# A change to a kernel

A Trainium2 kernel in Tile. Each change is traced through the code before it is run; then its result is given, and at the end why.

## The inputs

From the reference program:

~~~python
D_MODEL = 1024
BATCH = 1
SEQ = 128
DEPTH = 1
DEC_BATCH = 1
DEC_SEQ = 1024
PAST_LEN = 128
GRID_W = 64
RWKV_WIDTH = D_MODEL // 2
HEAD_SIZE = 64
RWKV_HEADS = RWKV_WIDTH // HEAD_SIZE
CONV_WIDTH = D_MODEL - RWKV_WIDTH
CONV_GROUPS = 8
DECAY_LORA = 64
AAA_LORA = 64
GATE_LORA = 128
D_FF = 4 * D_MODEL
RWKV_SPLITS = (RWKV_WIDTH, RWKV_WIDTH, RWKV_WIDTH, DECAY_LORA, DECAY_LORA, AAA_LORA, AAA_LORA, GATE_LORA)
RWKV_OFFSETS = [int(o) for o in np.cumsum(RWKV_SPLITS)[:-1]]
RWKV_COLS = int(sum(RWKV_SPLITS))
IN_COLS = RWKV_COLS + 3 * CONV_WIDTH
NORM_EPS = 1e-6
GN_EPS = HEAD_SIZE * 1e-5
kernel_name = "hybrid_rwkv7_shortconv_diffusion_step"
_first_inputs = setup_inputs
_narrow_inputs = setup_inputs
~~~

The reference program's inputs, by name, type and shape:

~~~text
x_prompt: float32 [1, 128, 1024]
x_sample: float32 [1, 1024, 1024]
c: float32 [1, 1024]
state_rwkv_fwd: float32 [1, 1, 8, 64, 64]
state_rwkv_bwd: float32 [1, 1, 8, 64, 64]
c_ctx: float32 [1024]
w_mod: float32 [1, 1024, 6144]
b_mod: float32 [1, 6144]
norm1_g: float32 [1, 1024]
w_in: float32 [1, 1024, 3456]
mu_shift: float32 [1, 1920]
w0_f: float32 [1, 512]
w_w2_f: float32 [1, 64, 512]
w0_b: float32 [1, 512]
w_w2_b: float32 [1, 64, 512]
a0_f: float32 [1, 512]
w_a2_f: float32 [1, 64, 512]
a0_b: float32 [1, 512]
w_a2_b: float32 [1, 64, 512]
w_g2: float32 [1, 128, 512]
k_k: float32 [1, 512]
k_a: float32 [1, 512]
r_k: float32 [1, 8, 64]
ln_x_w: float32 [1, 512]
ln_x_b: float32 [1, 512]
conv_w: float32 [1, 3, 512]
conv_gain: float32 [1, 512]
w_out: float32 [1, 1024, 1024]
norm2_g: float32 [1, 1024]
w_ff1: float32 [1, 1024, 4096]
w_ff2: float32 [1, 4096, 1024]
final_g: float32 [1024]
~~~

## The kernel

This version passes the check below. Parts that the changes do not touch are left out, as marked.

~~~python
from contextlib import ExitStack
import concourse.bass as bass
import concourse.tile as tile
from concourse import mybir
from concourse._compat import with_exitstack
F32 = mybir.dt.float32
F32R = mybir.dt.float32r
F16 = mybir.dt.float16
AF = mybir.ActivationFunctionType
ALU = mybir.AluOpType
PSUM = bass.MemoryType.PSUM
DRAM = bass.MemoryType.DRAM
D = 1024
KD = D // 128
NT = 1152
TT = NT // 128
C = 64
NCH = NT // C
DFF = 4096
KAPPA = 0.6065306597126334
NN = 3
NW = NT // NN
class Order:
    HOP = {("pe", "dve"): 205.0, ("pe", "act"): 205.0, ("dve", "pe"): 170.0, ("act", "pe"): 185.0,
           ("act", "dve"): 150.0, ("dve", "act"): 130.0, ("act", "pool"): 170.0, ("pool", "dve"): 80.0,
           ("dve", "pool"): 150.0, ("pool", "act"): 110.0, ("pool", "pe"): 150.0}
    SLACK = 60.0
    LOAD = 1290.0
    TICK, COLUMNS = 10240.0 / 3, 3000.0
    class Task:
        def __init__(self, od, prio, gen, need=1):
            self.gen, self.prio, self.need = gen, prio, need
            self.ops, self.cond, self.ready, self.eager = [], None, None, False
            self.at = 0.0
            od.count += 1
            self.n = od.count
    def __init__(self):
        self.free = {"pe": 0.0, "dve": 0.0, "act": 0.0, "pool": 0.0, "dma": 0.0}
        self.log = {}
        self.columns = {}
        self.table = None
        self.sub = 0.0
        self.cur = None
        self.count = 0
        self.tasks = []
        self.banks, self.refs, self.held = {}, {}, set()
    @staticmethod
    def box(ap):
        st = ap.ap[0][0]
        p0, f0 = (ap.offset // st, ap.offset % st) if st else (0, ap.offset)
        f1 = f0 + sum((n - 1) * s for s, n in ap.ap[1:]) + 1
        return ap.tensor.name, p0, p0 + ap.ap[0][1], f0, f1
    def room(self, ap):
        b = self.box(ap)
        return (b[0], 0, 128, 0, 1 << 20) if b[0] in self.banks else b
    def start(self, eng, bi, bo, pe=None):
        t = 0.0
        if pe:
            t = self.sub + pe[1] * (1 if self.warm(self.sub) else 2)
        for wr, bs in ((False, bi), (True, bo)):
            for nm, p0, p1, f0, f1 in bs:
                for q0, q1, g0, g1, te_, en, w in self.log.get(nm, ()):
                    if (wr or w or nm in self.banks) and p0 < q1 and q0 < p1 and f0 < g1 and g0 < f1 and en != eng:
                        t = max(t, te_ + self.HOP.get((en, eng), 70.0))
        return t
    def emit(self, opts, outs, ins, fn, tail=0.0, pe=None, table=None):
        op = (opts, [self.room(a) for a in outs], [self.room(a) for a in ins], fn, tail, pe, table,
              self.cur is not None and self.cur.eager)
        if self.cur is None:
            return self.issue(op, self.choose(op)[1])
        for b in op[1] + op[2]:
            if b[0] in self.refs:
                self.refs[b[0]] += 1
        self.cur.ops.append(op)
    def post(self, fn):
        if self.cur is None:
            fn()
        else:
            self.cur.ops.append((None, (), (), fn, 0.0, None, None, False))
    def choose(self, op, at=0.0):
        best = None
        for eng, dur in op[0]:
            t = max(self.free[eng], self.start(eng, op[2], op[1], op[5]), at)
            u = max(t, self.free[eng] + self.switch(op))
            if best is None or u + dur < best[2]:
                best = (t if op[7] else u, eng, u + dur)
        return best
    def switch(self, op):
        return self.LOAD if op[6] and op[6] != self.table else 0.0
    def warm(self, t):
        return self.columns.get(int(t / self.TICK) - 1, 0.0) >= self.COLUMNS
    def behind(self, target, grace):
        k = int(self.now / self.TICK)
        return self.columns.get(k, 0.0) < target * (self.now / self.TICK - k) - grace
    def idle(self):
        return not any(t.ops for t in self.tasks)
    def issue(self, op, eng, at=0.0):
        opts, bo, bi, fn, tail, pe, table, _ = op
        t = max(self.free[eng] + self.switch(op), self.start(eng, bi, bo, pe), at)
        self.table = table or self.table
        d = dict(opts)[eng]
        if pe:
            k = int(t / self.TICK)
            if not self.warm(t):
                d *= 2
            self.columns[k] = self.columns.get(k, 0.0) + pe[0]
            self.sub = t + d * (0.5 if pe[2] else 0.0)
        e = self.free[eng] = t + d
        for w, bs in ((False, bi), (True, bo)):
            for nm, p0, p1, f0, f1 in bs:
                l = self.log.setdefault(nm, [])
                l.append((p0, p1, f0, f1, e + tail, eng, w))
                if len(l) > 40:
                    del l[0]
        return fn(eng)
    def last(self, name):
        l = self.log.get(name)
        return max(e[4] for e in l) if l else 0.0
    def free_banks(self):
        return [n for n, r in self.refs.items() if not r and n not in self.held]
    def bank(self):
        fr = self.free_banks()
        assert fr, "no bank left"
        n = min(fr, key=self.last)
        if self.cur is not None:
            self.fresh.append(n)
            self.held.add(n)
        return self.banks[n]
    def wait(self, t):
        self.cur.at = max(self.cur.at, t)
    def spawn(self, *a):
        self.tasks.append(Order.Task(self, *a))
    def advance(self, t):
        self.cur, self.fresh = t, []
        try:
            t.cond = next(t.gen)
        except StopIteration:
            t.gen = None
        self.cur = None
        for n in self.fresh:
            self.held.discard(n)
        t.ready = None
    def run(self, tasks):
        for t in tasks:
            self.spawn(*t)
        self.now = 0.0
        while self.tasks:
            moved = True
            while moved:
                moved = False
                for t in sorted(self.tasks, key=lambda t: (t.prio, t.n)):
                    while True:
                        while t.ops and t.ops[0][0] is None:
                            t.ops.pop(0)[3]()
                            moved = True
                        if t.ops or t.gen is None:
                            break
                        if t.cond is not None and not t.cond():
                            break
                        if len(self.free_banks()) < t.need:
                            break
                        self.advance(t)
                        moved = True
                self.tasks = [t for t in self.tasks if t.ops or t.gen is not None]
            best = None
            for t in self.tasks:
                if not t.ops:
                    continue
                if t.ready is None:
                    t.ready = self.choose(t.ops[0], t.at)
                s, eng, _ = t.ready
                if s < self.free[eng]:
                    t.ready = self.choose(t.ops[0], t.at)
            cand = [t for t in self.tasks if t.ops]
            if not cand:
                assert not self.tasks, "no task can go on"
                break
            f = min(cand, key=lambda t: (t.ready[0], t.prio, t.n))
            s0, eng = f.ready[0], f.ready[1]
            t = min((t for t in cand if t.ready[1] == eng and t.ready[0] <= s0 + self.SLACK),
                    key=lambda t: (t.prio, t.ready[0], t.n))
            r = self.choose(t.ops[0], t.at)
            if r != t.ready:
                t.ready = r
                if r[1] != eng or r[0] > s0 + self.SLACK:
                    continue
            op = t.ops.pop(0)
            for b in op[1] + op[2]:
                if b[0] in self.refs:
                    self.refs[b[0]] -= 1
            self.now = r[0]
            self.issue(op, r[1], t.at)
            t.ready, t.at = None, t.at if t.ops else 0.0
# ... lines 194 to 201 left out
):
    nc = tc.nc
    te, ve, se, ge, sy = nc.tensor, nc.vector, nc.scalar, nc.gpsimd, nc.sync
    od = Order()
    def size(ap):
        n = 1
        for _, c in ap.ap[1:]:
            n *= c
        return n
    def in_psum(ap):
        return ap.space == PSUM
    def aps(*xs):
        return [x for x in xs if isinstance(x, bass.AP)]
    def act(out, in_, func=AF.Copy, **kw):
        x = aps(kw.get("scale"), kw.get("bias"))
        d = (52 if in_psum(in_) else 94) + 47 * len(x) + size(in_) / 1.2
        od.emit([("act", d)], [out] + aps(kw.get("accum_out")), [in_] + x,
                lambda e: se.activation(out=out, in_=in_, func=func, **kw),
                table={AF.Ln: "ln", AF.Exp: "exp", AF.Tanh: "exp"}.get(func))
    def engines(eng, d):
        return [(e, d[e]) for e in ((eng,) if isinstance(eng, str) else eng)]
    ENG = {"dve": ve, "act": se, "pool": ge}
    def tt(out, a, b, op, eng="dve"):
        n = size(out)
        eng = ("dve", "pool") if eng == "any" else eng
        od.emit(engines(eng, {"dve": 69 + n * 1.04, "pool": 150 + n * 2.1}), [out], [a, b],
                lambda e: ENG[e].tensor_tensor(out=out, in0=a, in1=b, op=op))
    def tsc(out, a, s1, op0, s2=None, op1=None, eng="dve"):
        n, x = size(out), aps(s1, s2)
        d = {"dve": 69 + 61 * len(x) + n * (1.04 if in_psum(a) or in_psum(out) else 0.52),
             "pool": 260 + n * 3.4}
        def fn(e):
            if op1 is None:
                return ENG[e].tensor_scalar(out=out, in0=a, scalar1=s1, scalar2=None, op0=op0)
            return ENG[e].tensor_scalar(out=out, in0=a, scalar1=s1, scalar2=s2, op0=op0, op1=op1)
        od.emit(engines(eng, d), [out], [a] + x, fn)
    def stt(out, a, s, b, op0, op1):
        od.emit([("dve", 69 + size(out) * 1.04 + 61 * len(aps(s)))], [out], [a, b] + aps(s),
                lambda e: ve.scalar_tensor_tensor(out=out, in0=a, scalar=s, in1=b, op0=op0, op1=op1))
    def cp(out, in_, eng=("dve", "act")):
        n = size(out)
        d = {"dve": 69 + n * (1.04 if in_psum(in_) else 0.52), "act": (52 if in_psum(in_) else 94) + n / 1.2,
             "pool": 150 + n * 2.1}
        od.emit(engines(eng, d), [out], [in_],
                lambda e: se.activation(out=out, in_=in_, func=AF.Copy) if e == "act"
                else ENG[e].tensor_copy(out=out, in_=in_))
    def mul(out, in_, s):
        n = size(out)
        d = {"dve": 130 + n * (1.04 if in_psum(in_) else 0.52), "act": (99 if in_psum(in_) else 141) + n / 1.2}
        od.emit(engines(("dve", "act"), d), [out], [in_, s],
                lambda e: se.activation(out=out, in_=in_, func=AF.Copy, scale=s) if e == "act"
                else ve.tensor_scalar(out=out, in0=in_, scalar1=s, scalar2=None, op0=ALU.mult))
    def lin(out, in_, s, b, eng=("dve", "act")):
        n = size(out)
        d = {"dve": 191 + n * (1.04 if in_psum(in_) else 0.52), "act": (146 if in_psum(in_) else 188) + n / 1.2}
        od.emit(engines(eng, d), [out], [in_, s, b],
                lambda e: se.activation(out=out, in_=in_, func=AF.Identity, scale=s, bias=b) if e == "act"
                else ve.tensor_scalar(out=out, in0=in_, scalar1=s, scalar2=b, op0=ALU.mult, op1=ALU.add))
    def scan(out, a, b):
        od.emit([("dve", 80 + size(out) * 1.04)], [out], [a, b],
                lambda e: ve.tensor_tensor_scan(out=out, data0=a, data1=b, initial=0.0, op0=ALU.mult, op1=ALU.add))
    def fill(out, v):
        od.emit([("pool", 80 + size(out) * 0.9)], [out], [], lambda e: ge.memset(out, v))
    def pe_op(out, lhsT, rhs, fn):
        n, m = size(rhs), size(lhsT)
        f32 = lhsT.dtype == F32
        ldw = (m / 1.2 if lhsT.dtype != F16 else 20.0) + 5.0
        part = n * (2 if f32 else 1) / 2.4
        d = (part + max(part, ldw) if f32 else max(part, 26.0)) + 2.0
        if f32 and m == 64:
            d = max(80.0, 0.75 * d)
        elif f32 and m == 32:
            d /= 4
        cols = n * m * lhsT.ap[0][1] / 16384.0 * (4 if f32 else 1)
        od.emit([("pe", d)], [out], [lhsT, rhs], fn, 0.0, (cols, ldw, f32))
    def mm(out, lhsT, rhs, start=True, stop=True, **kw):
        pe_op(out, lhsT, rhs, lambda e: te.matmul(out, lhsT=lhsT, rhs=rhs, start=start, stop=stop, **kw))
    def tr(out, in_, identity):
        pe_op(out, in_, identity, lambda e: te.transpose(out=out, in_=in_, identity=identity))
    def dma(out, in_):
        n = size(out) * 4 * out.ap[0][1]
        od.emit([("dma", max(480.0, n / 350.0))], [out], [in_], lambda e: sy.dma_start(out=out, in_=in_), 1900.0)
    def split(src, hi, lo, eng="dve"):
        cp(hi, src)
        tt(lo, src, hi.bitcast(F32), ALU.subtract, eng)
    const = ctx.enter_context(tc.tile_pool(name="const", bufs=1))
    l_pool = ctx.enter_context(ExitStack())
    lp = l_pool.enter_context(tc.tile_pool(name="lora", bufs=1, side="right"))
    dram = ctx.enter_context(tc.tile_pool(name="dram", bufs=1, space=DRAM))
    p1 = ctx.enter_context(tc.tile_pool(name="p1", bufs=1))
    raws = [p1.tile([128, KD, 128], F32, name=f"raw{i}") for i in range(2)]
    w2s = [p1.tile([128, 2, KD, 128], F32R, name=f"w2_{i}") for i in range(2)]
    h_pool = ctx.enter_context(ExitStack())
    hT = h_pool.enter_context(tc.tile_pool(name="hT", bufs=1)).tile([128, 2, KD, NT], F32R, name="hT")
    q_pool = ctx.enter_context(ExitStack())
    hp = q_pool.enter_context(tc.tile_pool(name="hp", bufs=1))
    bon_d = dram.tile([4, 128, NT], F32, name="bon_d")
    qr_d = dram.tile([4, 2, 128, NCH, 2 * C], F32, name="qr_d")
    kb_d = dram.tile([4, 2, 128, NCH, 2 * C], F32, name="kb_d")
    v_d = dram.tile([4, 128, NCH, C], F32, name="v_d")
    o_d = dram.tile([8, 128, NT], F32, name="o_d")
    x1_d = dram.tile([TT, 128, D], F32, name="x1_d")
    gate_d = dram.tile([2, 2, D], F32, name="gate_d")
    def x_rows(i):
        return x_prompt[0] if i == 0 else x_sample[0, (i - 1) * 128:i * 128, :]
    def y_rows(i):
        return y_prompt[0] if i == 0 else y_sample[0, (i - 1) * 128:i * 128, :]
    HALF = ((0, slice(0, 64)), (1, slice(64, 128)))
    psum = ctx.enter_context(ExitStack())
    banks = psum.enter_context(tc.tile_pool(name="banks", bufs=1, space=PSUM))
    psum.enter_context(tc.manual_schedule())
    bank_t = [banks.tile([128, 512], F32, name=f"bank{i}") for i in range(8)]
    for b in bank_t:
        nm = od.box(b)[0]
        od.banks[nm], od.refs[nm] = b, 0
    def ps_get(shape, dt=F32):
        b = od.bank()
        n = 1
        for x in shape[1:]:
            n *= x
        v = (b if dt == F32 else b.bitcast(dt))[:, 0:n]
        if len(shape) == 3:
            v = v.rearrange("p (a b) -> p a b", b=shape[2])
        elif len(shape) == 4:
            v = v.rearrange("p (a b c) -> p a b c", b=shape[2], c=shape[3])
        return v
    def flag(f, *a):
        od.post(lambda: f(*a))
    def mark(d, key, v=True):
        od.post(lambda: d.__setitem__(key, v))
    def count(d, key=0):
        od.post(lambda: d.__setitem__(key, (d.get(key, 0) if isinstance(d, dict) else d[key]) + 1))
    def hold(ps):
        b = od.box(ps)[0]
        od.fresh.remove(b)
        return b
    def free(b):
        flag(od.held.discard, b)
    def part(state, end):
        while not end():
            if state[1] is not None:
                yield lambda: end() or state[1]()
                if not state[1]():
                    return
            try:
                state[1] = next(state[0])
            except StopIteration:
                return
            yield
    ident = const.tile([128, 128], F32, name="ident")
# ... lines 352 to 354 left out
    sc_t = const.tile([128, KD, 32], F32, name="sc")
    fill(sc_t, 0.0)
    sc = sc_t[:, :, 0:2]
    sel = const.tile([128, 2], F32, name="sel")
# ... lines 359 to 361 left out
    eps = const.tile([128, 3], F32, name="eps")
# ... lines 363 to 365 left out
    ident16 = const.tile([128, 128], F16, name="ident16")
    nident16 = const.tile([128, 128], F16, name="nident16")
    eye16 = lp.tile([128, C], F16, name="eye16")
    ones_blk = hp.tile([128, 128], F32, name="ones_blk")
    mean_blk = lp.tile([128, 128], F32, name="mean_blk")
    ones_full = const.tile([128, 128], F32, name="ones_full")
    scan_m = hp.tile([128, 6, C + 1], F32, name="scan_m")
    wmask = lp.tile([128, 2, 128], F32, name="wmask")
    lmask = lp.tile([128, 2, 6, C], F16, name="lmask")
    def aff(t, pattern, op, v, base, cm):
        od.emit([("pool", 200 + size(t) * 2.1)], [t], [t],
                lambda e: ge.affine_select(out=t, in_=t, pattern=pattern, compare_op=op, fill=v, base=base,
                                           channel_multiplier=cm))
# ... lines 379 to 408 left out
    prm = const.tile([128, 160], F32, name="prm")
# ... lines 410 to 419 left out
    def par(nm, i):
        return prm[:, rows[nm] + i:rows[nm] + i + 1]
    der = const.tile([128, 72], F32, name="der")
    modc = const.tile([128, 48, 2], F32, name="modc")
    s1 = const.tile([128, KD, 2], F32, name="s1")
    s2 = const.tile([128, KD, 2], F32, name="s2")
    lw_w = hp.tile([128, 512], F32, name="lw_w")
    lw_a = hp.tile([128, 512], F32, name="lw_a")
    lw_g = lp.tile([128, 512], F32, name="lw_g")
    zin = lp.tile([128, 4, 2, C], F32, name="zin")
    th_w = hp.tile([128, NT], F32, name="th_w")
    al_s = hp.tile([128, NT], F32, name="al_s")
    sg_s = lp.tile([128, NT], F32, name="sg_s")
    def dcol(i):
        return der[:, i:i + 1]
# ... lines 435 to 441 left out
    def w_cols(w, b, n=1):
        return w[0, :, b * 128:(b + n) * 128].rearrange("(k p) c -> p k c", p=128)
# ... lines 444 to 459 left out
        ps = ps_get([128, nb * 128])
# ... lines 461 to 465 left out
        ps = ps_get([128, nb, 2])
# ... lines 467 to 471 left out
    with tc.tile_pool(name="p0", bufs=1) as p0:
        xs_t = [p0.tile([128, D], F32, name=f"xt{i}") for i in range(TT)]
        wms = [p0.tile([128, KD, 256], F32, name=f"wm{i}") for i in range(4)]
        R0 = [p0.tile([128, 256], F32, name=f"R{i}") for i in range(2)]
        junk = hT[:, 1, KD - 1, 0:D]
        h32s = [p0.tile([128, 512], F32, name=f"h32_{i}") for i in range(3)]
        prs = [p0.tile([128, 128], F32, name=f"pr{i}") for i in range(2)]
        zs = p0.tile([128, 4, 2, C], F32, name="zs")
        ss = p0.tile([128, 2, 16], F32, name="ss")
# ... lines 481 to 514 left out
        def zin_task():
            for d, st in ((0, st_f), (1, st_b)):
                dma(zs[:, :, d, :], st[0, 0].rearrange("(j h) v k -> (h v) j k", h=2))
            yield
            ps = ps_get([128, 4, 2, C])
            for j in range(4):
                for d in range(2):
                    for h, p in HALF:
                        mm(ps[p, j, d, :], zs[p, j, d, :], ident[p, p])
            cp(zin, ps)
        def x_task():
            for i in range(TT):
                dma(xs_t[i], x_rows(i))
            for a, b in ((0, 5), (5, 9)):
                for i in range(a, b):
                    act(junk, xs_t[i], AF.Square, accum_out=ss[:, 0, i:i + 1])
                act(ss[:, 1, a:b], ss[:, 0, a:b], AF.Ln, scale=1.0 / D, bias=eps[:, 2:3])
                act(ss[:, 1, a:b], ss[:, 1, a:b], AF.Exp, scale=-0.5)
                for i in range(a, b):
                    tsc(xs_t[i], xs_t[i], ss[:, 1, i:i + 1], ALU.mult, eng=("dve", "pool"))
                    mark(ready, ("x", i))
                yield
# ... lines 537 to 568 left out
        sp = [split_task(), None]
        od.run([(0, par_task(0)), (1, x_task()), (1, mod_in_task()), (2, h_task(0)), (2, h_task(1)), (2, h_task(2)),
                (3, par_task(1)), (3, part(sp, lambda: nsplit[0] >= 2)), (4, mask_task()), (5, zin_task())])
    gm = lp.tile([128, 8, 2, NCH], F32, name="gm")
    eH = lp.tile([128, 8, NCH - 1], F32, name="eH")
    GROUPS = (1, 2, 0)
    TILES = [i for g in GROUPS for i in ((1, 2, 0) if g == 0 else range(3 * g, 3 * g + 3))]
    fs, ctx_f = q_pool, ctx.enter_context(ExitStack())
    if True:
        fr = fs.enter_context(tc.tile_pool(name="fr", bufs=1))
        def pads(pool, a, b, c):
            zp0[:] = [pool.tile([128, 130 + 4 * 66], F32, name=f"zp0_{i}") for i in range(a)]
            zpn[:] = [pool.tile([128, 6 * 66], F32, name=f"zpn_{i}") for i in range(b)]
            for z in zp0 + zpn:
                fill(z, 0.0)
            tmp[:] = [pool.tile([128, 6 * 66], F32, name=f"tmp{i}") for i in range(c)]
        zp0, zpn, tmp, zi, ti = [], [], [], [0, 0], [0]
        pads(fr, 2, 3, 3)
        def tl(name, shape, n):
            return [fr.tile(shape, F32, name=f"{name}{i}") for i in range(n)]
# ... lines 589 to 603 left out
        def pad(n, bufs=None):
            a, b = (zp0, zpn) if bufs is None else bufs
            if n == 0:
                z = a[zi[0] % len(a)]
                zi[0] += 1
                lat = z[:, 130:].rearrange("p (r q) -> p r q", q=66)
                return z, [(z[:, 1:129], z[:, 0:128], z[:, 2:130], slice(0, 128), None),
                           (lat[:, :, 1:65], lat[:, :, 0:64], lat[:, :, 2:66], slice(128, NW), 4)]
            z = b[zi[1] % len(b)]
            zi[1] += 1
            lat = z.rearrange("p (r q) -> p r q", q=66)
            return z, [(lat[:, :, 1:65], lat[:, :, 0:64], lat[:, :, 2:66], slice(0, NW), 6)]
        def rsh(ap, q):
            return ap if q is None else ap.rearrange("p (r q) -> p r q", q=64)
        def temp():
            ti[0] += 1
            return tmp[ti[0] % len(tmp)]
        def shifted(cb, n, ps, out, leave):
            z, views = pad(n)
            for v, _, _, sl, q in views:
                cp(v, rsh(ps[:, sl], q))
            leave()
            t, s = temp(), temp()
            for v, pv, nx, sl, q in views:
                tsc(rsh(t[:, sl], q), v, dcol(cb), ALU.mult)
                tt(rsh(s[:, sl], q), pv, nx, ALU.add, "any")
            stt(out, s[:, 0:NW], dcol(15 + cb), t[:, 0:NW], ALU.mult, ALU.add)
        ct_g = [None] * 3
        def take(cb, n, ps, leave):
# ... lines 633 to 638 left out
            elif cb == 14:
                shifted(cb, n, ps, sg_s[:, gs], leave)
                act(sg_s[:, gs], sg_s[:, gs], AF.Tanh, scale=0.5)
                tsc(sg_s[:, gs], sg_s[:, gs], 0.5, ALU.mult, 0.5, ALU.add)
            elif cb < 12:
# ... lines 644 to 647 left out
            elif cb < 19:
# ... lines 649 to 656 left out
                else:
                    sq = temp()[:, 0:NW]
                    act(sq, oc, AF.Square)
                    tt(sqs[:, gs], sqs[:, gs], sq, ALU.add, "any")
                dma(o_d[4 + i, :, gs], oc)
            elif cb < 23:
                cp(cs_c[n][:, 0:NW], ps)
                leave()
            else:
                i = cb - 23
                z, views = pad(n)
                for v, _, _, sl, q in views:
                    tt(v, rsh(ps[:, sl], q), rsh(cs_c[n][:, sl], q), ALU.mult)
                leave()
                wd = (130 + 4 * 66 if n == 0 else 6 * 66) - 2
                t = cs_c[n][:, 0:wd + 2]
                act(t[:, 1:1 + wd], z[:, 1:1 + wd], AF.Copy, scale=par("cw", 4 + i))
                stt(t[:, 1:1 + wd], z[:, 0:wd], par("cw", i), t[:, 1:1 + wd], ALU.mult, ALU.add)
                stt(t[:, 1:1 + wd], z[:, 2:2 + wd], par("cw", 8 + i), t[:, 1:1 + wd], ALU.mult, ALU.add)
                ct_g[n] = pad(n, ([t], [t]))
        TARGET, GRACE, LAG = 4000.0, 800.0, 0.0
        takes, ntake, nlast, due, PACE = [], [0], [0], [0.0], [0.0]
        def proj_task(part):
            for i, cb in part:
                yield lambda: nsplit[0] > i
                w2 = w2s[i % 2]
                for n in range(NN):
                    if cb < 12:
                        w, j = cb // 4, cb % 4
                        if 3 * j + n >= 4:
                            q = 3 * j + n - 4
                            yield lambda: ("rkv"[w], q) in done
                    yield lambda: len(takes) < (3 if i == 15 else 2)
                    ps = ps_get([128, NW])
                    bank = hold(ps)
                    m = 0
                    for k in range(KD):
                        due[0] += PACE[0]
                        if PACE[0]:
                            yield lambda: od.now >= due[0] - 300.0 or od.behind(TARGET, GRACE) or od.idle()
                            if od.now >= due[0] - 300.0:
                                od.wait(due[0])
                        due[0] = max(due[0], od.now - LAG)
                        for a, b in ((0, 0), (0, 1), (1, 0)):
                            mm(ps, w2[:, a, k, :], hT[:, b, k, n * NW:(n + 1) * NW], m == 0, m == 3 * KD - 1)
                            m += 1
                    if i == len(blocks) - 1:
                        count(nlast)
                    if n == NN - 1:
                        count(nproj)
                    flag(takes.append, (cb, n, ps, bank))
                    yield
        def take_task(n):
            for _ in range(n):
                yield lambda: len(takes) > 0
                cb, g, ps, bank = takes.pop(0)
                take(cb, g, ps, lambda: free(bank))
                if cb >= 15:
                    count(ntake)
        kk_done, kd_done, kk_used = {}, {}, {}
        def kk_task():
            for j in range(4):
                for g in range(NN):
                    gs = slice(g * NW, (g + 1) * NW)
                    yield lambda: ("k", j, g) in got and (j == 0 or kk_used.get((j - 1, g), 0) == 2)
                    act(kk_j[:, gs], k_g[(3 * j + g) % 4], AF.Square, scale=par("kk", j))
                    ps = ps_get([128, NW])
                    mm(ps, ones_blk, kk_j[:, gs])
                    cp(kk_j[:, gs], ps)
                yield
                act(kk_j, kk_j, AF.Ln, bias=eps[:, 0:1])
                act(kk_j, kk_j, AF.Exp, scale=-0.5)
                tsc(kk_j, kk_j, 0.5, ALU.mult)
                for g in range(NN):
# ... lines 731 to 735 left out
        def use(q, *kinds):
            def f():
                for k in kinds:
                    used[k, q] = used.get((k, q), 0) + 1
                    if used[k, q] == {"r": 3, "k": 2, "v": 1}[k]:
                        done[k, q] = True
            od.post(f)
        def front_task(d):
# ... lines 744 to 746 left out
            def v3(t):
                return t.rearrange("p (c t) -> p c t", t=C)
            for j in range(4):
                cols = slice(128 * j, 128 * j + 128)
                for g in range(NN):
# ... lines 752 to 782 left out
                    stt(a, a, 1.0, kk_j[:, gs], ALU.add, ALU.mult)
                    tt(qr[:, :, 1, :], v3(r), er, ALU.mult, "any")
                    stt(qr[:, :, 0, :], v3(kk_j[:, gs]), 2.0, eq, ALU.mult, ALU.mult)
                    count(kk_used, (j, g))
                    for h, p in HALF:
                        tt(kb[p, :, 1 - h, :], v3(kd)[p], es[p], ALU.mult, "any")
                        tt(kb[p, :, h, :], v3(a)[p], es[p], ALU.mult, "any")
                    use(q, "r", "k")
                    cs = slice(6 * g, 6 * g + 6)
# ... lines 792 to 795 left out
        def value_task():
            for j in range(4):
                for g in range(NN):
                    gs = slice(g * NW, (g + 1) * NW)
                    q = 3 * j + g
                    yield lambda: (j, g, 0) in kd_done and (j, g, 1) in kd_done
                    t = bt_g[0]
                    tt(t, kd_g[0], kd_g[1], ALU.add, "any")
                    mark(done, ("kd", q))
                    yield lambda: ("r", j, g) in got
# ... lines 806 to 826 left out
        gc, gr = fr.tile([128, 32], F32, name="gc"), fr.tile([32, 128], F32, name="gr")
        def mod_task():
            order = list(range(16, 48))
            for i in range(2):
                dma(wms[i], w_cols(w_mod, order[i]))
            for i, b in enumerate(order):
                yield
                yield from mod_rows(wms[i % 2], R1[0], b, 1)
                if i + 2 < len(order):
                    dma(wms[i % 2], w_cols(w_mod, order[i + 2]))
            for g, b in ((0, 16), (1, 40)):
# ... lines 838 to 842 left out
            cp(gr, ps)
            dma(gate_d.rearrange("g w (b q) -> (g w b) q", q=128), gr)
            r = rows["n2"]
            n2b = prm[:, r:r + 8].unsqueeze(2).to_broadcast([128, 8, 2])
            stt(s2, modc[:, 32:40, :], 1.0, n2b, ALU.add, ALU.mult)
        numbered = list(enumerate(blocks))
        od.run([(0, part(sp, lambda: nsplit[0] >= 16)), (1, front_task(0)), (1, front_task(1)), (0, kk_task()),
                (2, value_task(), 2), (3, proj_task(numbered[:15]), 2), (9, proj_task(numbered[15:16]), 4), (1, take_task(45), 0), (2, mod_task(), 2)])
        fs.close()
        sqs = h_pool.enter_context(tc.tile_pool(name="sqs", bufs=1)).tile([128, NT], F32, name="sqs")
        cf = ctx_f.enter_context(tc.tile_pool(name="cf", bufs=1))
        rb = ctx_f.enter_context(tc.tile_pool(name="rb", bufs=1))
        pads(cf, 1, 2, 1)
        cs_c = [cf.tile([128, 6 * 66], F32, name=f"cs{i}") for i in range(3)]
        oc_g = [cf.tile([128, NW], F32, name=f"oc{i}") for i in range(2)]
        NSLOT, NWORK, NLOAD, NB, PACE2 = 7, 4, 2, 2, 2150.0
        class Box:
            pass
        def sb(name, shape, dt=F32):
            return rb.tile(shape, dt, name=name)
        y_t = [sb(f"y{i}", [128, NCH, C]) for i in range(2)]
        f1_g = [sb(f"f1{i}", [128, NW]) for i in range(3)]
        u0s = [sb(f"u0{i}", [128, C]) for i in range(4)]
        zts = [sb(f"zt{i}", [128, C]) for i in range(4)]
        cnt = [0, 0]
        slots = []
        for i in range(NSLOT):
            S = Box()
            S.X = sb(f"X{i}", [128, 2, NB, 128])
            S.UV = sb(f"UV{i}", [128, 2, NB, C])
            S.Rb = sb(f"Rb{i}", [128, NB, C])
            S.nS = sb(f"nS{i}", [128, NB, C])
            S.bkT = sb(f"bkT{i}", [128, NB, 2, C])
            slots.append(S)
        bks = [sb(f"bk{i}", [128, NB, 128]) for i in range(NLOAD)]
        work = []
        for i in range(NWORK):
            W = Box()
            W.G = sb(f"G{i}", [128, NB, 2, 128])
            W.F = W.G[:, :, 0, 0:64]
            W.at = sb(f"at{i}", [128, NB, 128], F16)
            fill(W.at, 0.0)
            W.Al = sb(f"Al{i}", [128, NB, C], F16)
            W.cur = [sb(f"cur{i}_{q}", [128, 2, NB, C], F16) for q in range(2)]
            W.P16 = sb(f"P16{i}", [128, NB, C], F16)
            W.Fh = sb(f"Fh{i}", [128, NB, C], F16)
            work.append(W)
        PACE[0] = PACE2
        py = [b for b in bank_t if od.box(b)[0] not in od.held][:2]
        for b in py:
            od.held.add(od.box(b)[0])
        fin_done = [0] * 4
        Qs = {}
        yseen = {}
        loaded = []
        queue = []
        for j in range(4):
            for c in range(0, NCH, NB):
                queue.append((j, 0, c))
                queue.append((j, 1, c if c < 2 else NCH - c))
        nq = [0]
        def load_task():
            for j, d, c0 in queue:
                yield lambda: len(slots) > 0 and len(bks) > 0
                Q = Box()
                Q.d, Q.c0, Q.done, Q.n, Q.rest = d, c0, [0], nq[0], False
                nq[0] += 1
                Q.S, Q.bk = slots.pop(0), bks.pop(0)
                S, cs = Q.S, slice(c0, c0 + NB)
                dma(Q.bk, kb_d[j, d, :, cs, :])
                for h, p in HALF:
                    dma(S.X[p, h], qr_d[j, d, p, cs, :])
                    q = HALF[1 - h][1]
                    dma(S.UV[q, h], v_d[j, q, cs, :])
                    fill(S.X[q, h], 0.0)
                for i in range(NB):
                    mark(Qs, (j, d, c0 + i), Q)
                flag(loaded.append, Q)
        def prep_worker(W):
            while True:
                yield lambda: len(loaded) > 0 or not more[0]
                if not loaded:
                    return
                Q = loaded.pop(0)
                more[0] -= 1
                od.cur.prio = 1 + 1e-3 * Q.n
                yield from prep_task(W, Q)
        more = [len(queue)]
        def rest_task(W, Q):
            S, G, at, Al = Q.S, W.G, W.at, W.Al
            ps = ps_get([128, NB, 2, C])
            for i in range(NB):
                tr(ps[:, i].rearrange("p h c -> p (h c)"), Q.bk[:, i, :], ident)
            cp(S.bkT, ps)
            flag(bks.append, Q.bk)
            for h, p in HALF:
                q = HALF[1 - h][1]
                cp(S.X[q, h], G[q, :, h, :], ANY)
            for h, p in HALF:
                cp(S.Rb[p], G[p, :, h, 64:128], ANY)
            for h, p in HALF:
                tt(Al[p], G[p, :, h, 0:64], at[p, :, p], ALU.subtract, "any")
            flag(setattr, Q, "rest", True)
            count(Q.done)
            yield
        ANY = ("dve", "act", "pool")
        def prep_task(W, Q):
            S, bk, d = Q.S, Q.bk, Q.d
            X = S.X
            G, F, at, Al, P16, Fh = W.G, W.F, W.at, W.Al, W.P16, W.Fh
            def bc(t, n, p=slice(0, 128)):
                return t.unsqueeze(1).to_broadcast([p.stop - p.start, NB, n])
            def each(f):
                for i in range(NB):
                    for h, p in HALF:
                        f(p, i)
            ps = ps_get([128, NB, 2, 128])
            for i in range(NB):
                mm(ps[:, i], bk[:, i, :], X[:, :, i, :])
            tt(G, ps, wmask[:, d, :].unsqueeze(1).unsqueeze(1).to_broadcast([128, NB, 2, 128]), ALU.mult)
            for h, p in HALF:
                cp(at[p, :, p], G[p, :, h, 0:64])
            tt(at, at, bc(ident16, 128), ALU.add, "any")
            yield
            od.spawn(1.5 + 1e-3 * Q.n, rest_task(W, Q))
            cur = W.cur[0]
            ps = ps_get([128, NB, C])
            for i in range(NB):
                mm(ps[:, i, :], at[:, i, :], eye16)
            tt(cur[:, 0], ps, bc(lmask[:, d, 0, :], C), ALU.mult)
            for h, p in HALF:
                tt(cur[p, 1], at[p, :, p], bc(lmask[p, 1 - d, 0, :], C, p), ALU.mult, "any")
            yield
            for l in range(1, 6):
# ... lines 977 to 982 left out
                for i in range(NB):
                    for h, p in HALF:
                        mm(ps[p, 0, i, :], cur[p, 1, i, :], P16[p, i, :])
                        if l < 5:
# ... lines 987 to 997 left out
            for i in range(NB):
                mm(ps[:, i, :], at[:, i, :], cur[:, 0, i, :])
                mm(ps[:, i, :], ident16, cur[:, 0, i, :], False, True, skip_group_check=True)
                mm(ps[:, i, :], nident16, eye16, False, True, skip_group_check=True)
                for h, p in HALF:
                    mm(ps[p, i, :], Al[p, i, :], cur[p, 0, i, :], False, True, skip_group_check=True)
            Fl, H = Al, P16
            act(Fh, ps, AF.Copy, scale=1024.0)
            cp(cur[:, 1], pt)
            stt(Fl, ps, 1024.0, Fh, ALU.mult, ALU.subtract)
            yield
            ps = ps_get([128, NB, C])
            for i in range(NB):
                for h, p in HALF:
                    mm(ps[p, i, :], Fh[p, i, :], cur[p, 1, i, :], True, False)
                    mm(ps[p, i, :], Fl[p, i, :], cur[p, 1, i, :], False, True)
            act(H, ps, AF.Copy, scale=1.0 / 1024)
            stt(F, ps, 1.0 / 1024, cur[:, 1], ALU.mult, ALU.subtract)
            yield
            ps = ps_get([128, NB, C])
# ... lines 1018 to 1021 left out
        def chain_step(j, d, c, psY, yi, kind):
            Q = Qs[j, d, c]
            i = c - Q.c0
            S = Q.S
            X, UV = S.X, S.UV
# ... lines 1027 to 1029 left out
            ps = ps_get([128, C])
            for h, p in HALF:
                mm(ps[p, :], X[:, h, i, 0:64], UV[:, h, i, :])
            cnt[d] ^= 1
# ... lines 1034 to 1079 left out
        def chain_task(d):
            for j in range(4):
                jd = 2 * j + d
                y = y_t[j % 2]
                if j >= 2:
                    yield lambda: fin_done[j - 2] == 3
                psY = py[d].rearrange("p (c t) -> p c t", t=C)
                for c0 in range(0, NCH, NB):
                    first = c0 if not d or c0 < 2 else NCH - c0
                    cs = [first + (NB - 1 - i if d else i) for i in range(NB)]
                    yield lambda: (j, d, first) in Qs and Qs[j, d, first].done[0] == 2
                    Q = Qs[j, d, first]
                    for c in cs:
                        if c0 <= 2 and c == cs[0]:
                            i = c - Q.c0
                            for h, p in HALF:
                                if c0 == 0:
                                    fill(Q.S.UV[p, h, i, :], 0.0)
                                else:
                                    mul(Q.S.UV[p, h, i, :], zin[p, j, d, :], gm[p, jd, 1 - d, c:c + 1])
                        kind = "mid"
                        if c0 == 0 and c == cs[1]:
                            kind = "ctxend"
                        if c0 == NCH - NB and c == cs[1]:
                            kind = "end"
                        yield from chain_step(j, d, c, psY, (c - 2) % 4 if c >= 2 else 4 + c, kind)
                    flag(slots.append, Q.S)
                    if c0 == 0:
                        w0, n, i0 = 0, 2, 4
                    elif c0 % 4 == 0:
                        w0, n, i0 = first - (first - 2) % 4, 4, 0
                    else:
                        continue
                    if (w0 < 10) == (d == 0):
                        cp(y[:, w0:w0 + n, :], psY[:, i0:i0 + n, :])
                    else:
                        yield lambda: (j, w0) in yseen
                        tt(y[:, w0:w0 + n, :], psY[:, i0:i0 + n, :], y[:, w0:w0 + n, :], ALU.add)
                    count(yseen, (j, w0))
            free(od.box(py[d])[0])
# ... lines 1120 to 1143 left out
        def finish_worker(g):
            for j in range(4):
                od.cur.eager = j == 3
                yield from finish_task(j, g, f1_g[g])
        def conv_norm_task():
            od.cur.eager = True
            for n in range(NN):
                sl = slice(n * NW, (n + 1) * NW)
                yield lambda: ntake[0] > 33 + n
                ps = ps_get([128, NW])
                mm(ps, ones_full, sqs[:, sl])
                act(sqs[:, sl], ps, AF.Ln, scale=1.0 / 512, bias=eps[:, 2:3])
                act(sqs[:, sl], sqs[:, sl], AF.Exp, scale=-0.5)
                mark(ready, ("rs", n))
        def wo_task():
            g0 = rows["gain"]
            gain = prm[:, g0:g0 + 4].unsqueeze(2).to_broadcast([128, 4, 128])
            yield lambda: nsplit[0] == len(blocks)
            for c in range(KD):
                raw, sl = raws[c % 2], slice(c * 128, (c + 1) * 128)
                dma(raw, w_cols(w_out, c))
                yield lambda: nlast[0] > c // 3
                tt(raw[:, 4:8], raw[:, 4:8], gain, ALU.mult, "any")
                split(raw, hT[:, 0, :, sl], hT[:, 1, :, sl], "any")
            mark(ready, "wo")
        o2s = w2s + [hT[:, :, :, D:D + 128]]
        oload, oproj = [0], [0] * TT
        outs = {}
        def o_task():
            yield lambda: "wo" in ready and fin_done[2] == 3
            for x, i in enumerate(TILES):
                sl = slice(i * 128, (i + 1) * 128)
                o32, o2, rs = raws[x % 2], o2s[x % 3], sqs[:, sl]
                yield lambda: x < 2 or ("o3", x - 2) in ready
                dma(o32[:, 4:8], o_d[4:8, :, sl].rearrange("k p t -> p k t"))
                dma(o32[:, 0:3], o_d[0:3, :, sl].rearrange("k p t -> p k t"))
                yield lambda: ("rs", i // 3) in ready
                tt(o32[:, 4:8], o32[:, 4:8], rs.unsqueeze(1).to_broadcast([128, 4, 128]), ALU.mult, "any")
                yield lambda: x < 3 or oproj[x - 3] == 2
                for ks in (slice(4, 8), slice(0, 3)):
                    split(o32[:, ks], o2[:, 0, ks], o2[:, 1, ks], "any")
                mark(ready, ("o", x))
                count(oload)
        def o3_task():
            for x, i in enumerate(TILES):
                sl = slice(i * 128, (i + 1) * 128)
                o32, o2 = raws[x % 2], o2s[x % 3]
                yield lambda: ("o", x) in ready and ("fin", 3, i // 3) in ready
                dma(o32[:, 3], o_d[3, :, sl])
                split(o32[:, 3], o2[:, 0, 3], o2[:, 1, 3], "any")
                mark(ready, ("o3", x))
        def oproj_task(x, n):
            o2 = o2s[x % 3]
            yield lambda: ("o", x) in ready
            ps = ps_get([128, 512])
            bank = hold(ps)
            od.cur.need = 0
            for k in (4, 5, 6, 7, 0, 1, 2, 3):
                if k == 3:
                    yield lambda: ("o3", x) in ready
                for m, (a, b) in enumerate(((0, 0), (0, 1), (1, 0))):
                    mm(ps, o2[:, a, k, :], hT[:, b, k, n * 512:(n + 1) * 512], k == 4 and m == 0, k == 3 and m == 2)
                yield
            flag(outs.__setitem__, (x, n), (ps, bank))
            count(oproj, x)
        EARLY = 3
        ot, o3t = [o_task(), None], [o3_task(), None]
        od.run([(0, chain_task(0)), (0, chain_task(1)), (0, load_task(), 0), (0, part(sp, lambda: False))] +
               [(1, prep_worker(W), 2) for W in work] + [(3, finish_worker(g), 2) for g in (1, 0, 2)] +
               [(0.5, proj_task(numbered[16:]), 1), (2, take_task(36), 0), (1, conv_norm_task(), 2), (5, wo_task())] +
               [(4, part(ot, lambda: oload[0] >= EARLY), 0), (2, part(o3t, lambda: ("o3", EARLY - 1) in ready), 0)] +
               [(4 + x, oproj_task(x, n), 3) for x in range(EARLY) for n in range(2)])
    ctx_f.close()
    l_pool.close()
    raw_f = [r.rearrange("p k c -> p (k c)") for r in raws[::-1]]
    w1_f = w2s[:]
    h2_pool = ctx.enter_context(ExitStack())
    h2 = h2_pool.enter_context(tc.tile_pool(name="h2p", bufs=1, side="right")).tile([128, 2, KD, NT], F32R, name="h2")
    NB1 = DFF // 128
    nw1, nw2, nff1, nff2 = [0], [0], [0], [0]
    h2n, f1q = [0] * NN, []
    group_of = [m // 2 if m < NB1 - 4 else NB1 // 2 - 2 for m in range(NB1)]
    NG = group_of[-1] + 1
    w2_f = []
    def w2_buf(m):
        return w1_f[(m + 1) % 2].rearrange("p a k c -> p a (k c)") if m == NB1 - 1 else w2_f[m % 3]
    def ffw_task():
        yield lambda: ("o3", TT - 2) in ready and oproj[TT - 3] == 2
        for m in range(NB1):
            raw, w1 = raw_f[2 * m % len(raw_f)], w1_f[m % 2]
            dma(raw.rearrange("p (k c) -> p k c", c=128), w_cols(w_ff1, m))
            yield lambda: nff1[0] >= m - 1
            split(raw.rearrange("p (k c) -> p k c", c=128), w1[:, 0], w1[:, 1], "any")
            count(nw1)
            yield lambda: len(raw_f) > 2
            raw = raw_f[(2 * m + 1) % len(raw_f)]
            dma(raw, w_ff2[0, m * 128:(m + 1) * 128, :])
            yield lambda: nff2[0] >= group_of[m - 3] + 1 if 3 <= m < NB1 - 1 else nff1[0] >= m
            w2 = w2_buf(m)
            split(raw, w2[:, 0], w2[:, 1], "any")
            count(nw2)
    def ff1_task():
        for m in range(NB1):
            yield lambda: nw1[0] > m and (m < 4 or nff2[0] > group_of[m - 4])
            for n in GROUPS:
                yield lambda: len(f1q) < 2 and h2n[n] == 3
                ps = ps_get([128, NW])
                bank = hold(ps)
                q = 0
                for k in range(KD):
                    for a, b in ((0, 0), (0, 1), (1, 0)):
                        mm(ps, w1_f[m % 2][:, a, k, :], h2[:, b, k, n * NW:(n + 1) * NW], q == 0, q == 3 * KD - 1)
                        q += 1
                flag(f1q.append, (m, n, ps, bank))
            count(nff1)
    fp_s, ff1_s = [ffw_task(), None], [ff1_task(), None]
    with tc.tile_pool(name="p3", bufs=1) as p3:
        def tl3(name, shape, n, dt=F32):
            return [p3.tile(shape, dt, name=f"{name}{i}") for i in range(n)]
        mxs, xts, h3s = tl3("mx", [128, D], 2), tl3("x3", [128, D], 2), tl3("h3", [128, 4, 128], 2)
        ss3 = tl3("ss", [128, 2], 2)
        ga = p3.tile([128, D], F32, name="ga")
        gone = [0]
        def x1_task(q):
            for x in range(q, TT, 2):
# ... lines 1269 to 1273 left out
                if x == 0 or i == 0:
                    dma(ga, gate_d[0, w:w + 1, :].to_broadcast([128, D]))
                for n in range(2):
                    yield lambda: (x, n) in outs
# ... lines 1278 to 1280 left out
                count(gone)
                tt(xt, xt, mx, ALU.add, "any")
                dma(x1_d[i], xt)
                act(mx, xt, AF.Square, accum_out=ss[:, 0:1])
                act(ss[:, 1:2], ss[:, 0:1], AF.Ln, scale=1.0 / D, bias=eps[:, 2:3])
                act(ss[:, 1:2], ss[:, 1:2], AF.Exp, scale=-0.5)
                tsc(mx, xt, ss[:, 1:2], ALU.mult)
# ... lines 1288 to 1304 left out
    fa = ctx.enter_context(tc.tile_pool(name="fa", bufs=1))
    facc = fa.tile([128, TT, D], F32, name="facc")
    f1_f = [fa.tile([128, 2, NT], F32R, name=f"f1f{i}") for i in range(4)]
    raw_f.append(fa.tile([128, D], F32, name="rf"))
    w2_f += [fa.tile([128, 2, D], F32R, name=f"w2f{i}") for i in range(3)]
    rls = [fa.tile([128, NW], F32, name=f"rl{i}") for i in range(2)]
    sf = fa.tile([128, 2, 16], F32, name="sf")
    f2q = []
    f1done = {}
    def f1_task():
        for x in range(NB1 * NN):
            yield lambda: len(f1q) > 0
            m, n, ps, bank = f1q.pop(0)
            rl, f1, sl = rls[x % 2], f1_f[m % 4], slice(n * NW, (n + 1) * NW)
            act(rl, ps, AF.Relu)
            free(bank)
            tt(rl, rl, rl, ALU.mult)
            cp(f1[:, 0, sl], rl)
            tt(f1[:, 1, sl], rl, f1[:, 0, sl].bitcast(F32), ALU.subtract, "any")
            mark(f1done, (m, n))
# ... lines 1325 to 1343 left out
    def f2_task():
        for x in range(NG * TT * 2):
            yield lambda: len(f2q) > 0
            g, i, n, ps, bank = f2q.pop(0)
            fs = facc[:, i, n * 512:(n + 1) * 512]
            if g == 0:
                act(fs, ps)
            else:
                tt(fs, ps, fs, ALU.add)
            free(bank)
            count(f2n)
    late = []
    def y_load_task():
        yield lambda: nff1[0] == NB1
        h2_pool.close()
        lt = ctx.enter_context(tc.tile_pool(name="late", bufs=1, side="right"))
        late[:] = [lt.tile([128, D], F32, name=f"late{i}") for i in range(12)]
        for w in range(2):
            dma(late[9 + w], gate_d[1, w:w + 1, :].to_broadcast([128, D]))
        dma(late[11], final_g.unsqueeze(0).to_broadcast([128, D]))
        for x, i in enumerate(TILES):
            dma(late[x], x1_d[i])
        mark(f1done, "late")
# ... lines 1367 to 1386 left out
_INS = ['x_prompt', 'x_sample', 'c', 'state_rwkv_fwd', 'state_rwkv_bwd', 'c_ctx', 'w_mod', 'b_mod',
# ... lines 1388 to 1390 left out
_OUTS = [((1, 128, 1024), 'float32'), ((1, 1024, 1024), 'float32'),
         ((1, 1, 8, 64, 64), 'float32'), ((1, 1, 8, 64, 64), 'float32')]
def kernel(**inputs):
# ... lines 1394 to 1400 left out
    for name in _INS:
        a = _np.ascontiguousarray(inputs[name])
        arrays[f"in_{name}_dram"] = a
        args.append(nc.dram_tensor(f"in_{name}_dram", a.shape, _mybir.dt.from_np(a.dtype), kind="ExternalInput").ap())
    for i, (shape, dtype) in enumerate(_OUTS):
        dt = _mybir.dt.from_np(_np.dtype(dtype))
        args.append(nc.dram_tensor(f"out_{i}_dram", shape, dt, kind="ExternalOutput").ap())
# ... lines 1408 to 1413 left out
~~~

## The check

Each version is built for the chip and then run in the instruction-level simulator with its race detector on. The run must end, and the outputs must be finite and agree with the reference within bounds. A version can fail by a data race, a semaphore race, a deadlock, NaN or inf, wrong values, a read of memory that it has not written, or a refusal by the build. The simulator fills memory that was never written with NaN and refuses most reads of bytes that still belong to an earlier tile. Tile gives a tile its slot at its first write; tiles of one tag take their slots in the order in which the code first writes them, while other ready work may be reordered; a deadlock over slots is found when the kernel is built.

## Change 1, to the kernel above

~~~diff
--- before.py
+++ after.py
@@ -674,7 +674,7 @@
                 stt(t[:, 1:1 + wd], z[:, 0:wd], par("cw", i), t[:, 1:1 + wd], ALU.mult, ALU.add)
                 stt(t[:, 1:1 + wd], z[:, 2:2 + wd], par("cw", 8 + i), t[:, 1:1 + wd], ALU.mult, ALU.add)
                 ct_g[n] = pad(n, ([t], [t]))
-        TARGET, GRACE, LAG = 4000.0, 800.0, 0.0
+        TARGET, GRACE, LAG = 4400.0, 800.0, 0.0
         takes, ntake, nlast, due, PACE = [], [0], [0], [0.0], [0.0]
         def proj_task(part):
             for i, cb in part:
@@ -855,7 +855,7 @@
         pads(cf, 1, 2, 1)
         cs_c = [cf.tile([128, 6 * 66], F32, name=f"cs{i}") for i in range(3)]
         oc_g = [cf.tile([128, NW], F32, name=f"oc{i}") for i in range(2)]
-        NSLOT, NWORK, NLOAD, NB, PACE2 = 7, 4, 2, 2, 2150.0
+        NSLOT, NWORK, NLOAD, NSET, NB, PACE2 = 7, 4, 2, 1, 2, 2150.0
         class Box:
             pass
         def sb(name, shape, dt=F32):
@@ -875,6 +875,13 @@
             S.bkT = sb(f"bkT{i}", [128, NB, 2, C])
             slots.append(S)
         bks = [sb(f"bk{i}", [128, NB, 128]) for i in range(NLOAD)]
+        sets = []
+        for i in range(NSET):
+            Z = Box()
+            Z.b = sb(f"Zb{i}", [128, 2, NB, 128], F32R)
+            Z.X = sb(f"ZX{i}", [128, 2, 2, NB, 128], F32R)
+            fill(Z.X, 0.0)
+            sets.append(Z)
         work = []
         for i in range(NWORK):
             W = Box()
@@ -894,7 +901,7 @@
         fin_done = [0] * 4
         Qs = {}
         yseen = {}
-        loaded = []
+        loaded, came = [], []
         queue = []
         for j in range(4):
             for c in range(0, NCH, NB):
@@ -914,9 +921,19 @@
                     dma(S.X[p, h], qr_d[j, d, p, cs, :])
                     q = HALF[1 - h][1]
                     dma(S.UV[q, h], v_d[j, q, cs, :])
-                    fill(S.X[q, h], 0.0)
                 for i in range(NB):
                     mark(Qs, (j, d, c0 + i), Q)
+                flag(came.append, Q)
+        def cut_task():
+            for _ in queue:
+                yield lambda: len(came) > 0 and len(sets) > 0
+                Q = came.pop(0)
+                Q.Z = Z = sets.pop(0)
+                cp(Z.b[:, 0], Q.bk)
+                tt(Z.b[:, 1], Q.bk, Z.b[:, 0].bitcast(F32), ALU.subtract, "any")
+                for h, p in HALF:
+                    cp(Z.X[p, 0, h], Q.S.X[p, h])
+                    tt(Z.X[p, 1, h], Q.S.X[p, h], Z.X[p, 0, h].bitcast(F32), ALU.subtract, "any")
                 flag(loaded.append, Q)
         def prep_worker(W):
             while True:
@@ -957,8 +974,11 @@
                     for h, p in HALF:
                         f(p, i)
             ps = ps_get([128, NB, 2, 128])
+            Z = Q.Z
             for i in range(NB):
-                mm(ps[:, i], bk[:, i, :], X[:, :, i, :])
+                for m, (a, b) in enumerate(((0, 0), (0, 1), (1, 0))):
+                    mm(ps[:, i], Z.b[:, a, i, :], Z.X[:, b, :, i, :], m == 0, m == 2)
+            flag(sets.append, Z)
             tt(G, ps, wmask[:, d, :].unsqueeze(1).unsqueeze(1).to_broadcast([128, NB, 2, 128]), ALU.mult)
             for h, p in HALF:
                 cp(at[p, :, p], G[p, :, h, 0:64])
@@ -1208,7 +1228,7 @@
             count(oproj, x)
         EARLY = 3
         ot, o3t = [o_task(), None], [o3_task(), None]
-        od.run([(0, chain_task(0)), (0, chain_task(1)), (0, load_task(), 0), (0, part(sp, lambda: False))] +
+        od.run([(0, chain_task(0)), (0, chain_task(1)), (0, load_task(), 0), (1, cut_task(), 0), (0, part(sp, lambda: False))] +
                [(1, prep_worker(W), 2) for W in work] + [(3, finish_worker(g), 2) for g in (1, 0, 2)] +
                [(0.5, proj_task(numbered[16:]), 1), (2, take_task(36), 0), (1, conv_norm_task(), 2), (5, wo_task())] +
                [(4, part(ot, lambda: oload[0] >= EARLY), 0), (2, part(o3t, lambda: ("o3", EARLY - 1) in ready), 0)] +
~~~

### Trace

1. Hunks in order.
 - `TARGET` goes from 4000 to 4400; `od.behind` reads it in the pacing of `proj_task`.
 - `NSET = 1` joins the constants.
 - New `sets`: `Zb` [128,2,2,128] F32R and `ZX` [128,2,2,2,128] F32R in pool `rb`; `ZX` is memset once on GpSimd.
 - New list `came`.
 - `load_task` loses `fill(S.X[q, h], 0.0)` and appends to `came`.
 - New `cut_task` splits `Q.bk` and `S.X[p, h]` into high and low parts, then appends to `loaded`.
 - `prep_task` replaces one F32 matmul per `i` by three F32R matmuls and returns `Z`.
 - `od.run` gains `(1, cut_task(), 0)`.

2. `TARGET`. It is read only in `od.now >= due[0] - 300.0 or od.behind(TARGET, GRACE) or od.idle()`. A larger target makes the projection count as behind sooner. The disjunct `od.idle()` still releases it when no task has operations. Order changes, data do not; closed.

3. Space. This total is near the limit, so it goes in bytes per partition, padded to 32.
 - const, visible tiles: 512+1024+32+32+256+256+512+640+288+384+64+64 = 4064.
 - lora: 128+512+1024+1536+2048+2048+4608+1152+544 = 13600.
 - p1: 8192+16384 = 24576.
 - hT 73728 and sqs 4608.
 - cf: four pad or temporary tiles at 1600, three `cs` at 1600, two `oc` at 1536 = 14272.
 - rb before: y 9216, f1 4608, u0 1024, zt 1024, seven slots of 2048+1024+512+512+1024 = 5120 giving 35840, bks 2048, four workers of 2048+512+256+1024+256+256 = 4352 giving 17408; sum 71168.
 - Before: 206016. `Zb` is 2·2·128·4 = 2048 and `ZX` is 2·2·2·128·4 = 4096, so after: 212160.
 The Trainium skill's SBUF page gives about 208 KiB usable, about 212,800 bytes. That leaves about 650. Pools `hp` and `fr` are closed by `fs.close()` before `rb` opens, and `p0` has ended. Left-out lines could hold a small tile in `const` or `lp`; nothing printed does. It fits on the printed lines, tightly.

4. Who needs the removed zero fill? `S.X[q, h]` held zeros for the old `mm(ps[:, i], bk[:, i, :], X[:, :, i, :])`, which contracted all 128 partitions. That matmul now reads `Z.X`. The next printed writer is `rest_task`: `cp(S.X[q, h], G[q, :, h, :], ANY)`, which covers the whole [64,2,128] block for both h. The printed reader, `chain_step`'s `X[:, h, i, 0:64]`, runs after `Qs[j, d, first].done[0] == 2`, and one of those two counts is posted by `rest_task` after the copies. So no printed read meets unwritten bytes. Some lines of `prep_task` (977-982, 987-997, 1018-1021) are left out and might name `X`; the printed ones do not.

5. Are the zeros in `Z.X` lasting? `cut_task` writes `Z.X[p, 0, h]` and `Z.X[p, 1, h]` with p = 0:64 for h=0 and 64:128 for h=1. The opposite halves, 64:128 for h=0 and 0:64 for h=1, are written only by the memset. Trip 0, trip 36 and trip 71 touch the same blocks, so one fill serves all 72 entries. The matmul reads [128, 2, 128] for b = 0 or 1, all of it written before.

6. Operand values and flags. Terms (0,0), (0,1), (1,0) are hi·hi, hi·lo, lo·hi; the dropped lo·lo is second order. The same three-term scheme feeds the projections. `m == 0` starts, `m == 2` stops. For i=0, columns 0:256 of the bank; for i=1, columns 256:512. The Trainium skill's PSUM page says a `first_mm` clears bits over the whole bank, not data, and that overlapping open groups lose sums. Here group 0 has finished its three before group 1 starts, since the task's operations leave in list order, and no other task holds that bank while `refs` is positive. Data of group 0 stay; closed. Output per matmul is 256 fp32, within one bank.

7. Legality of the new operands. `cp` from F32 into F32R on VectorE or ScalarE and `tt(..., "any")` into F32R already occur in `split`. Both inputs of each new subtract start on the same partition (0 with 0, 64 with 64), so no differing quadrants. `Z.b[:, a, i, :]` is [128,128] stationary, with contiguous columns; `Z.X[:, b, :, i, :]` steps 256 between h, partition in dim 0. GpSimd touches no PSUM. One operand form is new: `fill(Z.X, 0.0)` is a memset whose output dtype is F32R, while printed fills go to F32 or F16. The Trainium skill does not say whether that is refused; zero is exact in either format. This stays an open build risk without a line to confirm it.

8. Does one set deadlock? Trip 0: load takes slot 0 and bk 0, posts `came`; cut takes the only Z, so `sets` is empty; after six operations `loaded` gets Q0. A free worker with two free banks pops it, queues six matmuls, then `flag(sets.append, Z)`. That posts before the multiply into `G`, so Z returns without depending on the chain. Trip 1: cut waits for it, proceeds. Later trip: slots may be empty until the chain posts `slots.append`, but the chain needs only Qs already in `came` or `loaded`, in queue order, and `cut_task` has `need` 0. `bks` return from `rest_task`, spawned after the matmul. Last: 72 pops of `came` match 72 appends; `more` reaches 0 and workers return. No circular wait.

9. Reuse hazards. Cut for Q1 writes `Z.b` after Q0's matmuls have been emitted, because Z is returned behind them in the list; Tile then orders the write after those reads. `Q.bk` is refilled only after `rest_task`'s transposes, emitted after the cut read it. `Q.S.X[p, h]` is read by cut after its DMA was emitted. `Q.Z` is set before `loaded.append`, so `Z = Q.Z` is defined. No pair is left unordered.

10. Accuracy. The Gram product `G` feeds the inverse in `prep_task`, with a refinement via `Fh` and `Fl`. Error after the split is near fp32 level if the high part rounds as in the projections, so finite wrong values are not indicated.

11. Weighing. The riskiest access is the read of `S.X[q, h]` without its fill, closed by `cp(S.X[q, h], G[q, :, h, :], ANY)` ahead of `count(Q.done)`. What remains possible is a build refusal: the margin of about 650 bytes or the F32R memset. Neither is shown to fail, so the forecast is a pass.

Verdict before the run: it passes the check (chance of passing: 69 in 100).

### Result

The version was refused by the build.

~~~text
AssertionError: memset: ap has dtype dt.float32r, which MEMSET cannot write (the compiler back end fails NEFF generation with NCC_IXCG864, an ISA check); memset a float32 bitcast of the access pattern instead, ap.bitcast(dt.float32), which fills it with the constant's float32 bits (a float32r matmul truncates the low 12 mantissa bits of whatever the tile holds)
  line 264, in fill: od.emit([("pool", 80 + size(out) * 0.9)], [out], [], lambda e: ge.memset(out, v))
  line 70, in emit: return self.issue(op, self.choose(op)[1])
  line 115, in issue: return fn(eng)
  line 264, in <lambda>: od.emit([("pool", 80 + size(out) * 0.9)], [out], [], lambda e: ge.memset(out, v))
~~~

## Trying a fix

Step 7 of the trace left this fault open as a build risk. The refused memset is `fill(Z.X, 0.0)`, whose tile `ZX` change 1 declares F32R. A repair can hand `fill` a float32 view of the same bytes, so that the matmul operand keeps its dtype.

~~~diff
--- before.py
+++ after.py
@@ -881,5 +881,5 @@
             Z.b = sb(f"Zb{i}", [128, 2, NB, 128], F32R)
             Z.X = sb(f"ZX{i}", [128, 2, 2, NB, 128], F32R)
-            fill(Z.X, 0.0)
+            fill(Z.X.bitcast(F32), 0.0)
             sets.append(Z)
         work = []
~~~

The memset then writes float32 zeros over the whole of `ZX`, and zero has no mantissa bits for a float32r matmul to lose. The element size is unchanged, so `box` gives the same ranges and no space is added. Other printed fills go to F32 or F16 tiles. The refusal came before `od.run`, so the margin of about 650 bytes, the order of tasks and left-out uses of `S.X` are still untested and carry the remaining risk. Chance of passing: 77 in 100.

The patched version passed the check.

The run confirms the repair for the check; the patched version was not run on a chip. The patch cures the fault: the memset writes the same zero bytes through a permitted dtype, adds no order and gives up no part of the change. The forecast's "The refusal came before `od.run`" is true only of the third printed call; two `od.run` calls had already gone through. No other printed fill needs mending.

## Why change 1 failed

The rule that decides the case is that MEMSET may write a float32 bitcast but not float32r itself, and it comes from the build's message. `fill` issues `ge.memset(out, v)` on the access pattern as given, so the dtype of the tile reaches the instruction. Before the change these lines were protected because the product read `bk` and `X` as F32 tiles, and `fill(S.X[q, h], 0.0)` wrote F32.

On a chip. The build refuses this version, so no program exists and nothing reaches a chip.

The trace in hindsight. Step 7 reached the place. It noted `fill(Z.X, 0.0)` as "a memset whose output dtype is F32R, while printed fills go to F32 or F16", then added "zero is exact in either format". That answers whether the value survives, not whether the instruction may write the dtype. Step 11 named it again, wrote "Neither is shown to fail" and forecast a pass.

The printed code gave a hint. The printed writes to float32r tiles outside the change are copies, subtractions or activations: `split` into `w2s`, `hT` and `w2_f`, the same pair into `f1_f`, and the `act` into `junk`, a slice of `hT`. Nothing printed showed that a memset may write F32R, so the one new operand form deserved more weight than the arithmetic around it.

The space sum in step 3 recounts to 206016 and 212160, with about 650 bytes left. The patched version keeps those tiles and passes, so the margin named as a second risk was not a fault. Steps 4, 5 and 8 hold on the printed lines.

To carry over. When a change adds a float32r tile that must start at zero or another constant, check which instruction fills it and the dtype of that instruction's access pattern. A memset of the float32r pattern itself is refused when the kernel is built, however exact the constant.
